# A change to a kernel

A Trainium2 kernel in raw Bass. Each change is traced through the code before it is run; then its result is given, and at the end why.

## The inputs

From the reference program:

~~~python
D_MODEL = 1024
BATCH = 1
SEQ = 1024
DEPTH = 1
N_MIXERS = 2
N_SB_LAYERS = (DEPTH + N_MIXERS - 1) // N_MIXERS
N_NSA_LAYERS = DEPTH // N_MIXERS
N_HEADS = 16
HEAD_DIM = 64
MIX_WIDTH = N_HEADS * HEAD_DIM
N_KV_HEADS = 4
GROUP = N_HEADS // N_KV_HEADS
SB_IN = 3 * MIX_WIDTH
NSA_IN = MIX_WIDTH + 6 * N_KV_HEADS * HEAD_DIM + 3 * N_HEADS
D_FF = ((8 * D_MODEL + 2) // 3 + 255) // 256 * 256
PLE_DIM = 256
Q_BLOCK = 128
REL_BUCKETS = 32
REL_MAX_DIST = 128
CMP_LEN = 32
CMP_STRIDE = 16
CMP_HIDDEN = 256
SEL_LEN = 64
SEL_TOPK = 16
WINDOW = 512
FORCED_SCORE = 100.0
EPS = 1e-6
_first_inputs = first_inputs
_narrow_inputs = first_inputs
EXPAND = 2
D_INNER = EXPAND * D_MODEL
D_CONV = D_INNER // 2
D_RET = D_INNER - D_CONV
RET_HEADS = 4
RET_QK_DIM = 256
RET_V_DIM = D_RET // RET_HEADS
CONV_WIDTH = 31
CHUNK = 128
ROPE_BASE = 10000.0
NORM_EPS = 1e-6
N_IN = 3 * D_CONV + 2 * RET_HEADS * RET_QK_DIM + 2 * D_RET
_first_inputs_2 = second_inputs
CHUNK_3 = 64
def setup_inputs(seed=0):
    out = dict(first_inputs(seed))
    for name, value in second_inputs(seed + 1).items():
        if name != "x":
            out[name + "_2"] = value
    for name, value in third_inputs(seed + 2).items():
        if name != "x":
            out[name + "_3"] = value
    return out
def setup_inputs(seed=0):
    import zlib
    import numpy as np
    out = dict(_drawn_inputs(seed))
    spreads = {}
    factors = {'conv_b_3': 2.71, 'ple_norm_w_3': 4.004}
    for name, (base, spread) in spreads.items():
        noise = np.random.default_rng([zlib.crc32(name.encode()), seed]).standard_normal(out[name].shape)
        drawn = base * np.exp(spread * noise) if base else spread * noise
        out[name] = __import__('jax').numpy.asarray(drawn.astype(out[name].dtype))
    for name, factor in factors.items():
        out[name] = (out[name] * factor).astype(out[name].dtype)
    return out
~~~

## The kernel

This version passes the check below. Parts that the changes do not touch are left out, as marked.

~~~python
from contextlib import ExitStack
import numpy as np
import concourse.bass as bass
from concourse import mybir
P = 128
D = 1024
KT = D // P
T = 1024
HALF = T // 2
F32 = mybir.dt.float32
F32R = mybir.dt.float32r
ACT = mybir.ActivationFunctionType
# ... lines 13 to 21 left out
RET_HEADS, RET_DIM = 4, 256
# ... lines 23 to 47 left out
for _name, _n, _dp, _du in PHASES:
# ... lines 49 to 68 left out
        for key in keys:
# ... lines 70 to 78 left out
        for key in keys:
# ... lines 80 to 84 left out
ATTN_UNIT, ATTN_PANEL, ATTN_FREED, ATTN_START, ATTN_FILLS, ATTN_END = attention_order()
# ... lines 86 to 94 left out
for _key in TURN_ORDER:
# ... lines 96 to 101 stand in the diff
PANEL_UNITS = {
# ... lines 103 to 111 left out
for _name in ("gate1", "s5_u", "xbc_first", "s5_z", "ssd_z", "xbc", "ssd_out", "gate3"):
    PANEL_UNITS[_name] = [2, 4]
COLS, _c = {}, 0
for _name, _n in [
    ("norm_mix", 8), ("norm_ffn", 8), ("norm_ple", 8), ("final_norm", 8),
    ("norm_g_2", 8), ("final_g_2", 8), ("norm_w_3", 8), ("ple_norm_w_3", 8), ("final_norm_w_3", 8),
    ("c_2", 8), ("ada_b_2", 24), ("conv_w_2", 8 * CONV_TAPS), ("conv_b_2", 8),
    ("conv_ln_g_2", 8), ("conv_ln_b_2", 8), ("ret_gn_g_2", 8), ("ret_gn_b_2", 8),
    ("conv_w_3", 16 * SSD_TAPS), ("conv_b_3", 16), ("s5_b_glu_3", 8), ("ssd_norm_w_3", 8),
# ... lines 121 to 126 left out
MOD_AFTER = {"ffn_first": {1: (0, 0), 2: (0, 1)}, "ffn": {1: (1, 0), 2: (1, 1), 7: (2, 0), 8: (2, 1)}}
# ... lines 128 to 138 stand in the diff
    def __add__(self, n):
# ... lines 140 to 147 left out
def units(name, i=None):
    return Count(i, UNITS[name], UNIT0[name])
def panels(name, i=None):
    return Count(i, PANELS[name], PANEL0[name])
def build(nc, ins, out, last=None):
# ... lines 153 to 157 left out
    with ctx:
        sems = {}
        def S(name):
            if name not in sems:
                sems[name] = ctx.enter_context(nc.semaphore(name))
            return sems[name]
        def sb(name, shape, dt=F32, stack=ctx):
            return stack.enter_context(nc.sbuf_tensor(name, shape, dt))
        def dram(name, shape):
            return nc.dram_tensor(name, shape, F32, kind="Internal").ap()
        banks = [ctx.enter_context(nc.psum_tensor(f"bank{b}", [P, 512], F32)) for b in range(8)]
# ... lines 169 to 176 left out
        mod = sb("mod", [P, 24])
        modg = sb("modg", [P, KT])
        eps = sb("eps", [P, 1])
# ... lines 180 to 182 left out
        dt = sb("dt", [P, CHUNKS, SSD_HEADS])
# ... lines 184 to 189 stand in the diff
        with ExitStack() as st:
            cf = sb("cf", [P, KT, 2], F32, st)
            ch = sb("ch", [P, KT, 2], F32R, st)
            cl = sb("cl", [P, KT, 2], F32R, st)
        dec = sb("dec", [P, 3, CHUNKS, SSD_HEADS])
        s5c = sb("s5c", [P, 12, S5_PAIRS])
        s5p = sb("s5p", [P, 2, S5_TAU + 1, S5_PAIRS])
        M = {name: mats[:, i, :] for i, name in enumerate(MATS)}
        def col(name, i, n=1):
            return cols[:, COLS[name][0] + i:COLS[name][0] + i + n]
        def norm_buffers(stack):
            return dict(sq=sb("sq", [P, 2, T], F32, stack), hn=sb("hn", [P, 4, HALF], F32, stack))
# ... lines 202 to 207 stand in the diff
            vtok = sb("vtok", [P, 2, CHUNKS, 2 * P], F32, st)
# ... lines 209 to 234 left out
        with ExitStack() as st:
# ... lines 236 to 238 left out
            gates = sb("gates", [P, 2, T], F32, st)
# ... lines 240 to 255 left out
        with ExitStack() as st:
# ... lines 257 to 259 left out
            cv = sb("cv", [P, KT, T], F32, st)
# ... lines 261 to 302 left out
        conv_spill = dram("conv_spill", [KT, P, T])
# ... lines 304 to 312 left out
        for th, i in ret_steps:
# ... lines 314 to 345 left out
        def ret_unit(kind, hd):
            return units("ret") + RET_UNIT[kind, hd]
# ... lines 348 to 449 left out
        def _(pe):
# ... lines 451 to 503 left out
            def s5_inputs(n):
# ... lines 505 to 508 left out
                for p in range(4):
                    for c in range(2):
                        for par in range(2):
                            rows = slice(par * S5_N, (par + 1) * S5_N)
                            mm = nc.tensor.matmul(banks[4 + c][rows, p * P:(p + 1) * P], w1[:, n % 2, c, p, rows],
                                                  u5[:, 8 * n + 2 * p + par, :], start=True, stop=True,
                                                  skip_group_check=True)
# ... lines 516 to 524 left out
            def s5_outputs(n):
# ... lines 526 to 530 left out
                for q in range(8):
                    rows = slice(q % 2 * S5_N, (q % 2 + 1) * S5_N)
                    for c in range(2):
                        mm = nc.tensor.matmul(banks[4 + q % 2][:, q // 2 * P + 1:(q // 2 + 1) * P],
                                              pb[rows, c, q // 2, :, :], s5[rows, c, 4 * n + q // 2, 0:S5_BLOCKS - 1],
# ... lines 536 to 548 stand in the diff
                    mm = nc.tensor.matmul(banks[bank + c // 4][:, c % 4 * P:(c % 4 + 1) * P],
                                          rv[:, row, c:c + 1].broadcast_to([P, P]), M["ident"], start=True, stop=True)
# ... lines 551 to 557 stand in the diff
                    norm_spread(name, 1, 2, "norm_spread")
            def out_two(unit, panel, high, low, norm=None, second=None):
# ... lines 560 to 791 left out
                        mm = nc.tensor.matmul(banks[2 + th][:, :], M["ones"], ot[:, m, th * HALF:(th + 1) * HALF],
                                              start=m == 0, stop=m == 1)
# ... lines 794 to 799 left out
                        mm = nc.tensor.matmul(banks[4][:, c:c + 1], qr[:, m, c * P:(c + 1) * P], M["ones"][:, 0:1],
                                              start=m == 0 and c == 0, stop=m == 1, skip_group_check=True)
# ... lines 802 to 831 left out
                    nc.tensor.matmul(banks[2 + th][:, :], M["ones"], acc[:, th * HALF:(th + 1) * HALF],
                                     start=True, stop=True).then_inc(S("mean_sum"), 1)
# ... lines 834 to 888 left out
                    nc.tensor.matmul(banks[seg_banks[q]][:, :], M["after"],
                                     mt[:, 4 * q:4 * q + 4, :].rearrange("p h t -> p (h t)"),
                                     start=True, stop=True).then_inc(S("seg_done"), 1)
# ... lines 892 to 917 left out
            def ssd_sums(c):
                pe.wait_ge(S("state_ready"), c + 2)
                pe.wait_ge(S("ssd_square"), c + 1)
                for g in range(SSD_GROUPS):
                    for m in range(2):
                        mm = nc.tensor.matmul(banks[7][:, g:g + 1], sq2[:, (2 * g + m) * P:(2 * g + m + 1) * P],
                                              M["ones"][:, 0:1], start=g == 0 and m == 0, stop=m == 1,
                                              skip_group_check=True)
# ... lines 926 to 963 left out
        def _(act):
            A = nc.scalar.activation
            def load_functions(table_set):
                act.add_instruction(mybir.InstLoadActFuncSet(
                    name=nc.get_next_instruction_name(), act_func_set_id=table_set, engine=act.engine,
                    ins=[], outs=[]))
# ... lines 970 to 991 stand in the diff
            def norm_high(name, i, mode="split"):
                th, k = i // KT, i % KT
                t, x = slice(th * HALF, (th + 1) * HALF), nb["hn"][:, i % 4, :]
                act.wait_ge(S("norm_scaled"), SPLIT0[name] + i + 1)
                if mode == "silu":
                    A(x, x, ACT.Silu, bias=col("conv_ln_b_2", k)).then_inc(S("norm_silu"), 1)
# ... lines 998 to 1003 left out
            def norm_highs(name, mode="split"):
                for i in range(2 * KT):
                    norm_high(name, i, mode)
# ... lines 1007 to 1020 stand in the diff
            act.wait_ge(S("c_ready"), 2)
# ... lines 1022 to 1033 stand in the diff
                    return
                if kind == "q":
                    if i >= 2:
                        act.wait_ge(S("scores_ready"), parts_before(8 * (i - 1)))
                    produced(act, a_unit(key))
                    A(qT[:, i % 2, u * HALF:(u + 1) * HALF], banks[u][:, :], ACT.Copy, scale=HEAD_DIM ** -0.5
                      ).then_inc(S(f"bank_free{u}"), 1)
                else:
                    if i >= 2:
                        act.wait_ge(S("value_done"), 16 * (i - 1))
                    produced(act, a_unit(key))
                    A(vtok[:, i % 2, 2 * u:2 * u + 2, :], banks[u % 2][:, :].rearrange("p (c n) -> p c n", n=2 * P),
                      ACT.Copy).then_inc(S(f"bank_free{u % 2}"), 1)
            def sigmoids(g, c):
# ... lines 1048 to 1051 left out
                for a in range(2):
                    n = parts_before(g, c) + a
                    if g >= 2:
                        act.wait_ge(S("at_full"), parts_before(g - 2, min(c, len(parts(g - 2)) - 1)) + a + 1)
# ... lines 1056 to 1059 left out
            def take_turned(g, c):
# ... lines 1061 to 1065 left out
                for a in range(2):
# ... lines 1067 to 1073 stand in the diff
            for g in range(STEPS):
# ... lines 1075 to 1090 left out
            if "ffn_first" in run:
# ... lines 1092 to 1107 left out
                def load_mod(n):
                    src = ins["mod_w"][n if isinstance(n, int) else bass.ds(n, 1)]
                    if not isinstance(n, int):
                        src = src.rearrange("o p x -> (o p) x")
                    act.dma_start(rawm[:, :, :].rearrange("p k n -> p (k n)"), src).then_inc(S("mod_in"), 16)
                act.wait_ge(S("norm_low"), SPLIT0["ffn"] + 2 * KT)
# ... lines 1114 to 1125 left out
            def side_take(name, norm):
                for m in range(2 * KT):
# ... lines 1128 to 1131 left out
                    if m >= 4:
# ... lines 1133 to 1148 stand in the diff
                    for th in range(2):
                        evicted(act, units("ffn_last") + (2 * k + th))
                    norm_square("ple", k)
# ... lines 1152 to 1158 stand in the diff
                act.wait_ge(S("conv_done"), CONV_DONE[n])
                act.dma_start(conv_spill[n], cout[:, n % 2, :] if n < KT - 1 else last_acc[:, :]
                              ).then_inc(S(f"conv_stored{n % 2}"), 16)
            def convolution(n):
# ... lines 1163 to 1170 left out
                if n == 1:
                    act.wait_ge(S("norm_low"), SPLIT0["first_final"] + 2 * KT)
                    act.dma_start(tabs[:, :, :], ins["rope"][0]).then_inc(S("tabs_in"), 16)
# ... lines 1174 to 1194 left out
            def retention(n):
# ... lines 1196 to 1216 left out
                for m in range(2):
                    A(qr[:, m, :], ot[:, m, :], ACT.Square).then_inc(S("o_square"), 1)
# ... lines 1219 to 1222 left out
                A(rv[:, 0, :], banks[4][:, 0:CHUNKS], ACT.Sqrt, bias=eps[:, 0:1], scale=1.0 / RET_DIM
                  ).then_inc(S("r_root"), 1)
# ... lines 1225 to 1230 stand in the diff
                        act.wait_ge(S("ry_done"), n * 4 + (2 * th + m + 1))
                        A(rh[:, m, t], ot[:, m, t], ACT.Copy).then_inc(S("rh_ready"), 1)
                    if n + 1 < RET_HEADS:
# ... lines 1234 to 1239 stand in the diff
                conv_store(KT - 2)
                for n in range(RET_HEADS):
# ... lines 1242 to 1251 stand in the diff
                act.wait_ge(S("norm_low"), SPLIT0["conv_ln"] + 2 * KT)
# ... lines 1253 to 1266 left out
                last = turn_unit("pw", "out", 3)
# ... lines 1268 to 1274 stand in the diff
                    n = i
                    unit = units(name, None if isinstance(i, int) else i)
# ... lines 1277 to 1443 left out
            if "glu" in run:
# ... lines 1445 to 1484 left out
                act.dma_start(pf[:, :, :], ins["p3"]).then_inc(S("side_in"), 16)
                side_high(2)
                last = turn_unit("glu", "out", 3)
                for k in range(KT):
                    for th in range(2):
                        evicted(act, last + (2 * k + th))
                    norm_square("ple3", k)
# ... lines 1492 to 1498 stand in the diff
        @block.vector
        def _(dve):
            V = nc.vector
            steps_done = 0
            def link(ins):
                nonlocal steps_done
# ... lines 1505 to 1514 stand in the diff
                link(V.tensor_tensor(rv[:, 2, :], rv[:, 1, :], rv[:, 1, :], ALU.mult))
                V.tensor_tensor(rv[:, 2, :], rv[:, 2, :], banks[4][:, KT:KT + CHUNKS], ALU.mult
                                ).then_inc(S("norm_second"), 1)
                dve.wait_ge(S("norm_root"), n + 2)
                link(V.reciprocal(rv[:, 4, :], rv[:, 3, :]))
                V.tensor_tensor(rv[:, 5, :], rv[:, 4, :], rv[:, 1, :], ALU.mult).then_inc(S("norm_inv"), 1)
            def norm_split(name, gain, mode="split", src=h):
                hn, n0 = nb["hn"], SPLIT0[name]
                spread = 2 * INV0[name]
                def scale(i):
# ... lines 1525 to 1527 left out
                    if i >= 4:
                        dve.wait_ge(S("norm_low"), n0 + i - 3)
                    V.scalar_tensor_tensor(hn[:, i % 4, :], src[:, k, th * HALF:(th + 1) * HALF], gain(k),
                                           banks[2 + th][:, :], ALU.mult, ALU.mult).then_inc(S("norm_scaled"), 1)
                def low(i):
# ... lines 1533 to 1540 left out
                    mm.then_inc(S("norm_low"), 1)
# ... lines 1542 to 1554 left out
            def gain(name):
                return lambda k: col(name, k)
            def side_low(n):
# ... lines 1558 to 1564 stand in the diff
                    for th in range(2):
                        t = slice(th * HALF, (th + 1) * HALF)
                        produced(dve, unit + (2 * n + th))
                        if gates is None:
                            V.tensor_tensor(h[:, n, t], banks[th][:, :], h[:, n, t], ALU.add
                                            ).then_inc(S(f"bank_free{th}"), 1)
# ... lines 1571 to 1577 stand in the diff
            def complex_product(link, out, x, y, tmp, conj=False, last=None):
# ... lines 1579 to 1583 left out
                if conj:
                    V.scalar_tensor_tensor(out[1], tmp[0], -1.0, tmp[1], ALU.mult, ALU.subtract).then_inc(last, 1)
                else:
                    link(TT(out[1], tmp[0], tmp[1], ALU.add))
            def s5_coefficients():
                k = [s5c[:, j, :] for j in range(12)]
                dve.wait_ge(S("s5_act"), 1)
                link(TT(k[4], k[0], k[3], ALU.mult))
                link(TT(k[6], k[1], k[3], ALU.mult))
                link(V.tensor_scalar(k[9], k[6], 1.0 / TURN, ROUND, ALU.mult, ALU.add))
                link(V.tensor_scalar(k[9], k[9], ROUND, None, ALU.subtract))
                for part in TURN_PARTS:
                    link(V.scalar_tensor_tensor(k[6], k[9], -part, k[6], ALU.mult, ALU.add))
                link(V.tensor_scalar(k[6], k[6], float(np.float32(np.pi)), -float(np.float32(np.pi)),
                                     ALU.min, ALU.max))
                V.tensor_copy(k[10], k[6]).then_inc(S("s5_angles"), 1)
                dve.wait_ge(S("s5_act"), 4)
                link(TT(k[8], k[8], k[8], ALU.mult))
                link(V.tensor_scalar(k[8], k[8], -2.0, 1.0, ALU.mult, ALU.add))
                pr, pi = s5p[:, 0], s5p[:, 1]
                link(V.memset(pr[:, 0, :], 1.0))
                link(V.memset(pi[:, 0, :], 0.0))
                link(TT(pr[:, 1, :], k[5], k[8], ALU.mult))
                link(TT(pi[:, 1, :], k[5], k[7], ALU.mult))
                for j in range(2, S5_TAU + 1):
                    complex_product(link, (pr[:, j, :], pi[:, j, :]), (pr[:, j - 1, :], pi[:, j - 1, :]),
                                    (pr[:, 1, :], pi[:, 1, :]), (k[9], k[10]))
                link(TT(k[9], k[0], k[0], ALU.mult))
                link(TT(k[10], k[1], k[1], ALU.mult))
                link(TT(k[9], k[9], k[10], ALU.add))
                link(V.reciprocal(k[11], k[9]))
                link(V.tensor_scalar(k[3], pr[:, 1, :], -1.0, None, ALU.add))
                link(TT(k[4], k[3], k[0], ALU.mult))
                link(TT(k[5], pi[:, 1, :], k[1], ALU.mult))
                link(TT(k[4], k[4], k[5], ALU.add))
                link(TT(k[5], pi[:, 1, :], k[0], ALU.mult))
                link(TT(k[6], k[3], k[1], ALU.mult))
# ... lines 1621 to 1631 stand in the diff
                    if i >= 2:
                        dve.wait_ge(S("scores_ready"), parts_before(8 * (i - 1)))
                    produced(dve, a_unit(key))
                    V.tensor_copy(kT[:, i % 2, u * HALF:(u + 1) * HALF], banks[u][:, :]
                                  ).then_inc(S(f"bank_free{u}"), 1)
                elif kind in ("out", "half"):
                    n, t = u // 2, slice(u % 2 * HALF, (u % 2 + 1) * HALF)
                    produced(dve, a_unit(key))
                    V.tensor_tensor(h[:, n, t], banks[u % 2][:, :], h[:, n, t], ALU.add
                                    ).then_inc(S(f"bank_free{u % 2}"), 1)
            def weights(g):
# ... lines 1643 to 1649 left out
                for a in range(2):
# ... lines 1651 to 1657 stand in the diff
                j, half = g // 8, g % 8 // 4
                weights(g + 1)
                for key in ATTN_FILLS[g, 0] + ATTN_FILLS[g, 1]:
                    attn_take(key)
                if g % 4 == 3:
                    dve.wait_ge(S("oh_ready"), g // 4 + 1)
                    V.tensor_tensor(ol[:, j % 2, half * HALF:(half + 1) * HALF], banks[5][:, :],
                                    oh[:, j % 2, half * HALF:(half + 1) * HALF].bitcast(F32), ALU.subtract
# ... lines 1666 to 1671 stand in the diff
# ... lines 1672 to 1682 left out
                def hidden_low(gh_before, parity, m):
                    for th in range(2):
                        dve.wait_ge(S("gh_ready"), gh_before + (2 * m + th + 1))
                        V.tensor_tensor(gl[:, parity, m, th * HALF:(th + 1) * HALF], gt[:, th, :],
                                        gh[:, parity, m, th * HALF:(th + 1) * HALF].bitcast(F32),
                                        ALU.subtract).then_inc(S("gl_ready"), 1)
                def modulation(n):
# ... lines 1690 to 1699 left out
                    V.tensor_reduce(m_, mdiag[:, :, :], mybir.AxisListType.X, ALU.add).then_inc(S("mod_step"), 1)
                    dve.wait_ge(S("mod_step"), n * 3 + 2)
                    V.tensor_tensor(m_, m_, b_, ALU.add).then_inc(S("mod_step"), 1)
# ... lines 1703 to 1707 left out
                with dve.Fori(0, TURNS["ffn"]) as i:
# ... lines 1709 to 1715 left out
# ... lines 1716 to 1723 stand in the diff
                    V.tensor_tensor(sg[:, m % 2, :], sg[:, m % 2, :], side[:, m // 2, t], ALU.mult
                                    ).then_inc(S("gated"), 1)
# ... lines 1726 to 1736 stand in the diff
                                       ).then_inc(S("gg_ready"), 1)
                dve.wait_ge(S("gg_ready"), 1)
                V.tensor_tensor(gg[:, :], modg[:, :], col("final_norm", 0, 8), ALU.mult).then_inc(S("gg_ready"), 1)
# ... lines 1740 to 1743 left out
                dve.wait_ge(S("norm_low"), SPLIT0["first_final"] + 2 * KT)
# ... lines 1745 to 1758 left out
            def conv_tap(n, k, acc, out):
                for th in range(2):
# ... lines 1761 to 1763 left out
                    if k == 0:
# ... lines 1765 to 1767 left out
                        V.tensor_scalar(o, a_in, w, col("conv_b_2", n), ALU.mult, ALU.add).then_inc(S("conv_step"), 1)
                        continue
                    dve.wait_ge(S("conv_step"), n * CONV_STEPS + (2 * k - 1 + th))
                    if k < CONV_TAPS - 1:
                        V.scalar_tensor_tensor(o, a_in, w, o, ALU.mult, ALU.add).then_inc(S("conv_step"), 1)
                    else:
                        if 2 <= n < KT - 1:
                            dve.wait_ge(S(f"conv_stored{n % 2}"), n // 2 * 16)
                        V.scalar_tensor_tensor(out(th), a_in, w, o, ALU.mult, ALU.add).then_inc(S("conv_done"), 1)
# ... lines 1777 to 1782 left out
            if "conv" in run:
                for n in range(KT - 1):
                    conv_input(n)
                    for k in range(CONV_TAPS):
# ... lines 1787 to 1792 stand in the diff
                    u0 = ret_unit("qk", n) + 4 * x
# ... lines 1794 to 1837 left out
                for th in range(2):
# ... lines 1839 to 1842 left out
                    for m in range(2):
                        dve.wait_ge(S("r_scaled"), n * 4 + (2 * th + m + 1))
                        V.scalar_tensor_tensor(ot[:, m, t], ot[:, m, t], col("ret_gn_b_2", 2 * n + m), rg[:, m, t],
                                               ALU.add, ALU.mult).then_inc(S("ry_done"), 1)
                for th in range(2):
                    t = slice(th * HALF, (th + 1) * HALF)
                    for m in range(2):
# ... lines 1850 to 1879 stand in the diff
                        for th in range(2):
                            t = slice(th * HALF, (th + 1) * HALF)
# ... lines 1882 to 2137 left out
            if "glu" in run:
                dve.wait_ge(S("h_back"), 16)
                for k in range(KT):
                    for th in range(2):
                        t = slice(th * HALF, (th + 1) * HALF)
                        produced(dve, units("ssd_out") + (2 * k + th))
                        TT(h[:, k, t], banks[th][:, :], h[:, k, t], ALU.add).then_inc(S(f"bank_free{th}"), 1)
                    dve.wait_ge(S("yg_high"), k + 1)
                    TT(y5l[:, k, :], yg[:, k % 2, :], y5h[:, k, :].bitcast(F32), ALU.subtract
                       ).then_inc(S("yg_low"), 1)
# ... lines 2148 to 2154 stand in the diff
                        for th in range(2):
# ... lines 2156 to 2168 left out
                               ).then_inc(S("vl_ready"), 1)
# ... lines 2170 to 2176 stand in the diff
# ... lines 2177 to 2180 left out
def lay_out(a):
    def tiles(w):
# ... lines 2183 to 2201 left out
    for key in sorted(ATTN_PANEL, key=lambda key: ATTN_PANEL[key]):
# ... lines 2203 to 2217 left out
    for kind, hd in RET_ORDER:
        parts = {"qk": (3, 4), "v": (5,), "out": ()}[kind]
# ... lines 2220 to 2246 left out
        elif name in ("dt_bias_3", "A_log_3", "ssd_D_3"):
# ... lines 2248 to 2293 left out
~~~

## The check

Each version is built for the chip and then run in the instruction-level simulator with its race detector on. The run must end, and the outputs must be finite and agree with the reference within bounds. A version can fail by a data race, a semaphore race, a deadlock, NaN or inf, wrong values, a read of memory that it has not written, or a refusal by the build. The simulator fills memory that was never written with NaN and refuses most reads of bytes that still belong to an earlier tile.

## Change 1, to the kernel above

~~~diff
--- before.py
+++ after.py
@@ -96,6 +96,7 @@
     _u = sum({"in": 4, "out": 16}[k] for k, _ in TURN_UNIT)
     TURN_UNIT[_key], TURN_PANEL[_key] = _u, len(TURN_FREED)
     TURN_FREED += [_u + n for n in {"in": [2, 4], "out": [8, 16]}[_key[0]]]
+CONV_LOADS = [2, 4, 0, 6]
 CONV_DONE = [2 * (n + 1) for n in range(KT)]
 S5_OUT_AFTER = {n + 7: n for n in range(8)}
 S5_ADD_AFTER = {e + 1: n for e, n in S5_OUT_AFTER.items()}
@@ -128,11 +129,17 @@
 MATS = ["ones", "ident", "after", "upto", "masked"]
 NORMS = [("mix", 1), ("ffn", 1), ("ple", 1), ("first_final", 2), ("conv_ln", 1), ("second_final", 2), ("ple3", 1),
          ("last_final", 1)]
-SQUARES_OF = dict(NORMS)
-SQUARES0, ROOT0, INV0, SPLIT0 = {}, {}, {}, {}
+NORMS_OF = dict(NORMS)
+ADDED_TILES = {"mix": 8, "conv_ln": 6, "ffn": 6, "ple": 6, "first_final": 6, "second_final": 4, "ple3": 6, "last_final": 6}
+SUMS_OF = {_name: KT - ADDED_TILES.get(_name, 1) + 1 for _name, _ in NORMS}
+SQUARES0, SUMMED0, ADDED0, ROOT0, INV0, SPLIT0 = {}, {}, {}, {}, {}, {}
 for _i, (_name, _n) in enumerate(NORMS):
-    SQUARES0[_name] = KT * sum(n for _, n in NORMS[:_i])
+    SQUARES0[_name] = KT * _i
+    SUMMED0[_name] = sum(SUMS_OF[m] for m, _ in NORMS[:_i])
+    ADDED0[_name] = sum(ADDED_TILES[m] * n - 1 for m, n in NORMS[:_i] if m in ADDED_TILES)
     ROOT0[_name], INV0[_name], SPLIT0[_name] = sum(n for _, n in NORMS[:_i]), _i, 2 * KT * _i
+def squares_added(name, k):
+    return ADDED0[name] + (2 * k + 1 if NORMS_OF[name] == 2 else k)
 class Count:
     def __init__(self, i, c, b):
         self.i, self.c, self.b = i, c, b
@@ -184,6 +191,7 @@
         da = sb("da", [P, CHUNKS, SSD_HEADS])
         with ExitStack() as st:
             rv = sb("rv", [P, 6, CHUNKS], F32, st)
+            gs = sb("gs", [P, 2, 2, KT], F32, st)
             gg = sb("gg", [P, KT], F32, st)
         dtmp = sb("dtmp", [P, CHUNKS, SSD_HEADS])
         expA = sb("expA", [P, SSD_HEADS])
@@ -202,6 +210,8 @@
         with ExitStack() as st:
             nb = norm_buffers(st)
         acc = nb["hn"][:, 0:2, :].rearrange("p a t -> p (a t)")
+        acc2 = nb["hn"][:, 2:4, :].rearrange("p a t -> p (a t)")
+        second_no = {"first_final": 0, "second_final": 1}
         with ExitStack() as st:
             qT = sb("qT", [P, 2, T], F32, st)
             kT = sb("kT", [P, 2, T], F32, st)
@@ -536,13 +546,25 @@
                                               start=c == 0, stop=c == 1, skip_group_check=True)
                 mm.then_inc(S("s5_carried"), 1)
             def norm_sum(name, k):
-                for j in range(SQUARES_OF[name]):
-                    n = SQUARES_OF[name] * k + j
-                    pe.wait_ge(S("norm_square"), SQUARES0[name] + n + 1)
+                last_added = ADDED_TILES.get(name, 1) - 1
+                if k < last_added:
+                    return
+                n = NORMS_OF[name]
+                ones = M["ones"][:, 0:1]
+                if k == last_added > 0:
+                    pe.wait_ge(S("norm_added"), squares_added(name, k))
+                    parts = [(acc, ones, slice(0, KT)), (acc2, ones, slice(KT, 2 * KT))][:n]
+                else:
+                    pe.wait_ge(S("norm_square"), SQUARES0[name] + k + 1)
+                    weights = ones if n == 1 else gs[:, second_no[name], :, k]
+                    parts = [(nb["sq"][:, k % 2, :], weights, slice(0, n * KT))]
+                for a, (x, weights, to) in enumerate(parts):
+                    sums = banks[4][:, to].rearrange("p (n c) -> p n c", c=KT)
                     for c in range(CHUNKS):
-                        mm = nc.tensor.matmul(banks[4][:, KT * j + c:KT * j + c + 1], nb["sq"][:, n % 2, c * P:(c + 1) * P],
-                                              M["ones"][:, 0:1], start=k == 0 and c == 0 and j == 0, stop=k == KT - 1, skip_group_check=True)
-                    mm.then_inc(S("norm_summed"), 1)
+                        mm = nc.tensor.matmul(sums[:, :, c], x[:, c * P:(c + 1) * P], weights,
+                                              start=k == last_added and c == 0 and a == 0, stop=k == KT - 1,
+                                              skip_group_check=True)
+                mm.then_inc(S("norm_summed"), 1)
             def norm_spread(name, row, bank, sem):
                 pe.wait_ge(S("norm_inv"), INV0[name] + 1)
                 for c in range(CHUNKS):
@@ -551,7 +573,7 @@
                     if c % 4 == 3:
                         mm.then_inc(S(sem), 1)
             def norm_end(name):
-                if SQUARES_OF[name] == 2:
+                if NORMS_OF[name] == 2:
                     norm_spread(name, 5, 2, "norm_spread")
                     norm_spread(name, 1, 5, "keep_spread")
                 else:
@@ -970,22 +992,23 @@
             def side_high(n):
                 act.wait_ge(S("side_in"), 16 * n)
                 A(ph[:, :, :], pf[:, :, :], ACT.Copy).then_inc(S("ph_ready"), 1)
-            def norm_square(name, k, src=h, gain=None):
-                for j in range(SQUARES_OF[name]):
-                    n = SQUARES_OF[name] * k + j
-                    if n >= 2:
-                        act.wait_ge(S("norm_summed"), SQUARES0[name] + n - 1)
-                    if j == 0:
-                        i = A(nb["sq"][:, n % 2, :], src[:, k, :], ACT.Square)
-                    else:
-                        i = A(nb["sq"][:, n % 2, :], src[:, k, :], ACT.Square, scale=gain(k))
-                    i.then_inc(S("norm_square"), 1)
+            def norm_square(name, k, src=h):
+                if k == 0 and name in ADDED_TILES:
+                    act.wait_ge(S("norm_low"), SPLIT0[name])
+                    A(acc[:, :], src[:, k, :], ACT.Square).then_inc(S("norm_square"), 1)
+                    return
+                added = ADDED_TILES.get(name, 0)
+                if k >= 2 and 1 <= k - 2 < added:
+                    act.wait_ge(S("norm_added"), squares_added(name, k - 2))
+                elif k >= 2:
+                    act.wait_ge(S("norm_summed"), SUMMED0[name] + max(k - 1 - max(added - 1, 0), 0))
+                A(nb["sq"][:, k % 2, :], src[:, k, :], ACT.Square).then_inc(S("norm_square"), 1)
             def norm_root(name):
                 A(rv[:, 4, 0:1], eps[:, 0:1], ACT.Sqrt)
-                act.wait_ge(S("norm_summed"), SQUARES0[name] + KT * SQUARES_OF[name])
+                act.wait_ge(S("norm_summed"), SUMMED0[name] + SUMS_OF[name])
                 A(rv[:, 0, :], banks[4][:, 0:CHUNKS], ACT.Sqrt, bias=eps[:, 0:1], scale=1.0 / D
                   ).then_inc(S("norm_root"), 1)
-                if SQUARES_OF[name] == 2:
+                if NORMS_OF[name] == 2:
                     act.wait_ge(S("norm_second"), sum(n == 2 and ROOT0[m] <= ROOT0[name] for m, n in NORMS))
                     A(rv[:, 3, :], rv[:, 2, :], ACT.Sqrt, bias=eps[:, 0:1], scale=1.0 / D
                       ).then_inc(S("norm_root"), 1)
@@ -1007,14 +1030,8 @@
             act.dma_start(cols[:, :], ins["cols"]).then_inc(S("setup"), 16)
             act.dma_start(mats[:, :, :], ins["mats"]).then_inc(S("setup"), 16)
             for k in range(0, KT, 2):
-                act.dma_start(h[:, k:k + 2, :], ins["x"][:, k:k + 2, :]).then_inc(S(f"x_in{k // 2}"), 16)
+                act.dma_start(h[:, k:k + 2, :], ins["x"][:, k:k + 2, :]).then_inc(S(f"pair_in{k // 2}"), 16)
             act.dma_start(s5c[:, 0:3, :], ins["s5_small"]).then_inc(S("s5_small_in"), 16)
-            act.wait_ge(S("eps"), 1)
-            for k in range(KT):
-                act.wait_ge(S(f"x_in{k // 2}"), 16)
-                norm_square("mix", k)
-            norm_root("mix")
-            norm_highs("mix")
             act.wait_ge(S("setup"), 32)
             for m in range(2):
                 A(cf[:, :, m], col("c_2", 0, KT), ACT.Silu).then_inc(S("c_ready"), 1)
@@ -1022,12 +1039,12 @@
             A(ch[:, :, :], cf[:, :, :], ACT.Copy).then_inc(S("c_ready"), 1)
             A(identr[:, :], M["ident"], ACT.Copy)
             A(maskr[:, :], M["masked"], ACT.Copy).then_inc(S("maskr_ready"), 1)
-            act.wait_ge(S("s5_small_in"), 16)
-            A(s5c[:, 3, :], s5c[:, 2, :], ACT.Exp).then_inc(S("s5_act"), 1)
-            act.wait_ge(S("s5_angles"), 1)
-            A(s5c[:, 5, :], s5c[:, 4, :], ACT.Exp).then_inc(S("s5_act"), 1)
-            A(s5c[:, 7, :], s5c[:, 6, :], ACT.Sin).then_inc(S("s5_act"), 1)
-            A(s5c[:, 8, :], s5c[:, 6, :], ACT.Sin, scale=0.5).then_inc(S("s5_act"), 1)
+            act.wait_ge(S("eps"), 1)
+            for k in range(KT):
+                act.wait_ge(S(f"pair_in{k // 2}"), 16)
+                norm_square("mix", k)
+            norm_root("mix")
+            norm_highs("mix")
             def attn_take(key):
                 kind, i, u = key
                 if kind not in ("q", "v"):
@@ -1067,7 +1084,15 @@
                     n = parts_before(g, c) + a
                     act.wait_ge(S("at_full"), n + 1)
                     A(at_[:, a, c * HALF:c * HALF + w], banks[6 + n % 2][:, :w], ACT.Copy).then_inc(S("at_ready"), 1)
-            for key in ATTN_START:
+            for key in ATTN_START[:2]:
+                attn_take(key)
+            act.wait_ge(S("s5_small_in"), 16)
+            A(s5c[:, 3, :], s5c[:, 2, :], ACT.Exp).then_inc(S("s5_act"), 1)
+            act.wait_ge(S("s5_angles"), 1)
+            A(s5c[:, 5, :], s5c[:, 4, :], ACT.Exp).then_inc(S("s5_act"), 1)
+            A(s5c[:, 7, :], s5c[:, 6, :], ACT.Sin).then_inc(S("s5_act"), 1)
+            A(s5c[:, 8, :], s5c[:, 6, :], ACT.Sin, scale=0.5).then_inc(S("s5_act"), 1)
+            for key in ATTN_START[2:]:
                 attn_take(key)
             for g in range(2):
                 sigmoids(g, 0)
@@ -1133,16 +1158,16 @@
                         norm_high(norm, m - 4)
                 for i in range(2 * KT - 4, 2 * KT):
                     norm_high(norm, i)
-            def gate_take(name, g, norm, gain):
+            def gate_take(name, g, norm):
                 for m in range(2 * KT):
                     produced(act, units(name) + m)
                     if m >= 2:
                         act.wait_ge(S("h_added"), 16 * g + m - 1)
                     A(sg[:, m % 2, :], banks[m % 2][:, :], ACT.Sigmoid).then_inc(S(f"bank_free{m % 2}"), 1)
                     if m % 2 and m >= 3:
-                        norm_square(norm, m // 2 - 1, gain=gain)
+                        norm_square(norm, m // 2 - 1)
                 act.wait_ge(S("h_added"), 16 * g + 16)
-                norm_square(norm, KT - 1, gain=gain)
+                norm_square(norm, KT - 1)
                 norm_root(norm)
             if "side1" in run:
                 for k in range(KT):
@@ -1152,7 +1177,7 @@
                 norm_root("ple")
                 side_take("side1", "ple")
             if "gate1" in run:
-                gate_take("gate1", 0, "first_final", lambda k: col("final_norm", k))
+                gate_take("gate1", 0, "first_final")
             if "conv" in run:
                 norm_highs("first_final", "mod")
             def conv_store(n):
@@ -1225,6 +1250,11 @@
                 if n == 0:
                     act.wait_ge(S("conv_stored0"), KT // 2 * 16)
                     act.wait_ge(S("conv_stored1"), (KT // 2 - 1) * 16)
+                if n == RET_HEADS - 1:
+                    act.wait_ge(S("conv_stored1"), KT // 2 * 16)
+                    for k in CONV_LOADS[:3]:
+                        act.dma_start(cv[:, k:k + 2, :], conv_spill[k:k + 2].rearrange("k p t -> p k t")
+                                      ).then_inc(S(f"pair_in{k // 2}"), 16)
                 for th in range(2):
                     t = slice(th * HALF, (th + 1) * HALF)
                     for m in range(2):
@@ -1234,6 +1264,11 @@
                         ret_v(n + 1, 1, th)
                 if n + 1 < RET_HEADS:
                     act.dma_start(tabs[:, :, :], ins["rope"][n + 1]).then_inc(S("tabs_in"), 16)
+                else:
+                    act.wait_ge(S("rl_ready"), n * 2 + 2)
+                    k = CONV_LOADS[3]
+                    act.dma_start(cv[:, k:k + 2, :], conv_spill[k:k + 2].rearrange("k p t -> p k t")
+                                  ).then_inc(S(f"pair_in{k // 2}"), 16)
             if "ret" in run:
                 for half in range(2):
                     ret_v(0, half)
@@ -1242,10 +1277,8 @@
                     retention(n)
             if "pw" in run:
                 all_evicted(act, "ret")
-                act.wait_ge(S("conv_stored1"), KT // 2 * 16)
-                act.dma_start(cv[:, :, :], conv_spill.rearrange("k p t -> p k t")).then_inc(S("cv_in"), 16)
-                act.wait_ge(S("ln_centered"), 2 * KT)
                 for k in range(KT):
+                    act.wait_ge(S("ln_centered"), 2 * k + 2)
                     norm_square("conv_ln", k, cv)
                 norm_root("conv_ln")
                 norm_highs("conv_ln", "silu")
@@ -1268,7 +1301,7 @@
                 for k in range(KT):
                     for th in range(2):
                         evicted(act, last + (2 * k + th))
-                    norm_square("second_final", k, gain=lambda k: col("final_g_2", k))
+                    norm_square("second_final", k)
                 norm_root("second_final")
             def spill_tiles(name, first, func, permuted=False):
                 for i in turns(act, 4):
@@ -1492,7 +1525,7 @@
                 norm_root("ple3")
                 side_take("side3", "ple3")
             if "gate3" in run:
-                gate_take("gate3", 1, "last_final", None)
+                gate_take("gate3", 1, "last_final")
             for k in range(KT):
                 act.wait_ge(S("h_final"), 2 * k + 2)
                 act.dma_start(out[:, k, :], h[:, k, :]).then_inc(S("stored"), 16)
@@ -1505,10 +1538,26 @@
                 steps_done += 1
                 ins.then_inc(S("vector_step"), 1)
                 dve.wait_ge(S("vector_step"), steps_done)
+            def norm_add(name, k):
+                if k >= ADDED_TILES[name]:
+                    return
+                dve.wait_ge(S("norm_square"), SQUARES0[name] + k + 1)
+                if k:
+                    dve.wait_ge(S("norm_added"), squares_added(name, k - 1))
+                    V.tensor_tensor(acc[:, :], acc[:, :], nb["sq"][:, k % 2, :], ALU.add
+                                    ).then_inc(S("norm_added"), 1)
+                if NORMS_OF[name] == 2:
+                    weight = gs[:, second_no[name], 1, k:k + 1]
+                    if k:
+                        mm = V.scalar_tensor_tensor(acc2[:, :], nb["sq"][:, k % 2, :], weight, acc2[:, :], ALU.mult,
+                                                    ALU.add)
+                    else:
+                        mm = V.tensor_scalar(acc2[:, :], acc[:, :], weight, None, ALU.mult)
+                    mm.then_inc(S("norm_added"), 1)
             def norm_inverse(name):
                 n = ROOT0[name]
                 dve.wait_ge(S("norm_root"), n + 1)
-                if SQUARES_OF[name] == 1:
+                if NORMS_OF[name] == 1:
                     V.reciprocal(rv[:, 1, :], rv[:, 0, :]).then_inc(S("norm_inv"), 1)
                     return
                 link(V.reciprocal(rv[:, 1, :], rv[:, 0, :]))
@@ -1558,7 +1607,7 @@
                 dve.wait_ge(S("ph_ready"), n)
                 V.tensor_tensor(pl[:, :, :], pf[:, :, :], ph[:, :, :].bitcast(F32), ALU.subtract
                                 ).then_inc(S("pl_ready"), 1)
-            def add_tiles(unit, gates=None, half_way=None):
+            def add_tiles(unit, gates=None, half_way=None, norm=None, then=None):
                 for n in range(KT):
                     if n == KT // 2 and half_way is not None:
                         half_way()
@@ -1571,7 +1620,19 @@
                         else:
                             V.scalar_tensor_tensor(h[:, n, t], banks[th][:, :], gates(n), h[:, n, t],
                                                    ALU.mult, ALU.add).then_inc(S(f"bank_free{th}"), 1)
+                    if norm is not None and n:
+                        norm_add(norm, n - 1)
+                    if then is not None:
+                        then(n)
             dve.wait_ge(S("setup"), 32)
+            link(V.memset(gs[:, :, 0, :], 1.0))
+            for n, name in enumerate(["final_norm", "final_g_2"]):
+                link(V.tensor_tensor(gs[:, n, 1, :], col(name, 0, KT), col(name, 0, KT), ALU.mult))
+            dve.wait_ge(S("c_ready"), 3)
+            V.tensor_tensor(cl[:, :, :], cf[:, :, :], ch[:, :, :].bitcast(F32), ALU.subtract
+                            ).then_inc(S("cl_ready"), 1)
+            for k in range(KT):
+                norm_add("mix", k)
             norm_inverse("mix")
             norm_split("mix", gain("norm_mix"))
             TT = V.tensor_tensor
@@ -1621,11 +1682,6 @@
                 link(TT(k[5], k[5], k[6], ALU.subtract))
                 link(TT(k[0], k[4], k[11], ALU.mult))
                 link(TT(k[1], k[5], k[11], ALU.mult))
-            dve.wait_ge(S("s5_small_in"), 16)
-            s5_coefficients()
-            dve.wait_ge(S("c_ready"), 3)
-            V.tensor_tensor(cl[:, :, :], cf[:, :, :], ch[:, :, :].bitcast(F32), ALU.subtract
-                            ).then_inc(S("cl_ready"), 1)
             def attn_take(key):
                 kind, i, u = key
                 if kind == "k":
@@ -1651,7 +1707,11 @@
                     dve.wait_ge(S("scanned"), 2 * g + a + 1)
                     V.tensor_tensor(ab[:, g % 2, a, 0:w - 1], ab[:, g % 2, a, 0:w - 1], fb[:, g % 2, a, 1:w], ALU.mult
                                     ).then_inc(S("a_ready"), 1)
-            for key in ATTN_START:
+            for key in ATTN_START[:4]:
+                attn_take(key)
+            dve.wait_ge(S("s5_small_in"), 16)
+            s5_coefficients()
+            for key in ATTN_START[4:]:
                 attn_take(key)
             weights(0)
             for g in range(STEPS):
@@ -1666,6 +1726,8 @@
                                     ).then_inc(S("ol_ready"), 1)
             for key in ATTN_END:
                 attn_take(key)
+                if key[2] % 2 and key[2] >= 3:
+                    norm_add("ffn", key[2] // 2 - 1)
             if "ffn_first" in run:
                 norm_inverse("ffn")
                 norm_split("ffn", gain("norm_ffn"))
@@ -1716,8 +1778,8 @@
                     add_tiles(unit + 32)
                     hidden_low(i * 8 + 8, 0, 1)
                 modulation(MOD_BATCHES - 1)
-                add_tiles(units("ffn_last"))
-            def gate_add(name, g):
+                add_tiles(units("ffn_last"), norm="ple")
+            def gate_add(name, g, norm):
                 for m in range(2 * KT):
                     t = slice(m % 2 * HALF, (m % 2 + 1) * HALF)
                     evicted(dve, units(name) + m)
@@ -1726,11 +1788,13 @@
                     dve.wait_ge(S("gated"), 16 * g + m + 1)
                     V.tensor_tensor(h[:, m // 2, t], h[:, m // 2, t], sg[:, m % 2, :], ALU.add
                                     ).then_inc(S("h_added"), 1)
+                    if m % 2 and m >= 3:
+                        norm_add(norm, m // 2 - 1)
             if "side1" in run:
                 norm_inverse("ple")
                 norm_split("ple", gain("norm_ple"))
             if "gate1" in run:
-                gate_add("gate1", 0)
+                gate_add("gate1", 0, "first_final")
             if "conv" in run:
                 dve.wait_ge(S("mod_step"), 3 * MOD_BATCHES)
                 V.scalar_tensor_tensor(modg[:, :], mod[:, 8:16], 1.0, col("norm_g_2", 0, 8), ALU.add, ALU.mult
@@ -1787,6 +1851,17 @@
                         conv_tap(n, k, lambda th: banks[2 + th][:, :],
                                  lambda th: cout[:, n % 2, th * HALF:(th + 1) * HALF])
                 conv_input(KT - 1)
+            def conv_total(n):
+                tiles = [k + m for k in CONV_LOADS for m in range(2)]
+                if n + 1 == KT:
+                    return
+                dve.wait_ge(S(f"pair_in{tiles[n + 1] // 2}"), 32)
+                if n == 0:
+                    V.tensor_tensor(acc[:, :], cv[:, tiles[0], :], cv[:, tiles[1], :], ALU.add
+                                    ).then_inc(S("mean_acc"), 2)
+                    return
+                dve.wait_ge(S("mean_acc"), n + 1)
+                V.tensor_tensor(acc[:, :], acc[:, :], cv[:, tiles[n + 1], :], ALU.add).then_inc(S("mean_acc"), 1)
             def retention(n):
                 dve.wait_ge(S("tabs_in"), n * 16 + 16)
                 for x, dst in enumerate((qr, kr)):
@@ -1850,30 +1925,27 @@
                         dve.wait_ge(S("rh_ready"), n * 4 + (2 * th + m + 1))
                         mm = V.tensor_tensor(rl[:, m, t], ot[:, m, t], rh[:, m, t].bitcast(F32), ALU.subtract)
                     mm.then_inc(S("rl_ready"), 1)
-                add_tiles(ret_unit("out", n), lambda n: mod[:, 16 + n:17 + n])
+                add_tiles(ret_unit("out", n), lambda n: mod[:, 16 + n:17 + n], then=conv_total if n == RET_HEADS - 1 else None)
             if "ret" in run:
                 for n in range(RET_HEADS):
                     retention(n)
             if "pw" in run:
-                dve.wait_ge(S("cv_in"), 16)
-                V.tensor_tensor(acc[:, :], cv[:, 0, :], cv[:, 1, :], ALU.add).then_inc(S("mean_acc"), 2)
-                for k in range(2, KT):
-                    dve.wait_ge(S("mean_acc"), k)
-                    V.tensor_tensor(acc[:, :], acc[:, :], cv[:, k, :], ALU.add
-                                    ).then_inc(S("mean_acc"), 1)
-                for th in range(2):
-                    dve.wait_ge(S("mean_sum"), th + 1)
-                    for k in range(KT):
+                for k in range(KT):
+                    for th in range(2):
+                        if k == 0:
+                            dve.wait_ge(S("mean_sum"), th + 1)
                         c_ = cv[:, k, th * HALF:(th + 1) * HALF]
                         V.scalar_tensor_tensor(c_, banks[2 + th][:, :], -1.0 / D, c_, ALU.mult, ALU.add
                                                ).then_inc(S("ln_centered"), 1)
+                    if k:
+                        norm_add("conv_ln", k - 1)
                 dve.wait_ge(S("ln_centered"), 2 * KT)
                 norm_inverse("conv_ln")
                 norm_split("conv_ln", gain("conv_ln_g_2"), "silu", cv)
                 for kind, i in TURN_ORDER:
                     unit = turn_unit("pw", kind, i)
                     if kind == "out":
-                        add_tiles(unit, lambda n: mod[:, 16 + n:17 + n])
+                        add_tiles(unit, lambda n: mod[:, 16 + n:17 + n], norm="second_final" if i == 3 else None)
                         continue
                     dve.wait_ge(S("cg_in"), i * 16 + 16)
                     for m in range(2):
@@ -2148,7 +2220,8 @@
                 for kind, i in TURN_ORDER:
                     unit = turn_unit("glu", kind, i)
                     if kind == "out":
-                        add_tiles(unit, half_way=(lambda: side_low(2)) if i == 3 else None)
+                        add_tiles(unit, half_way=(lambda: side_low(2)) if i == 3 else None,
+                                  norm="ple3" if i == 3 else None)
                         continue
                     dve.wait_ge(S("z5_in"), 16 * (i + 1))
                     for m in range(2):
@@ -2170,7 +2243,7 @@
                 norm_inverse("ple3")
                 norm_split("ple3", gain("ple_norm_w_3"))
             if "gate3" in run:
-                gate_add("gate3", 1)
+                gate_add("gate3", 1, "last_final")
                 norm_inverse("last_final")
                 dve.wait_ge(S("norm_spread"), 2 * INV0["last_final"] + 2)
                 for k in range(KT):
~~~

### Trace

1. The diff, hunk by hunk.
- Constants: CONV_LOADS, ADDED_TILES, SUMS_OF; new SQUARES0, SUMMED0, ADDED0.
- SBUF: `gs` [P,2,2,KT] between `rv` and `gg`; `acc2` views `hn[:,2:4]`.
- PE `norm_sum`: one summed tile, or `acc`/`acc2`, into bank 4.
- ACT `norm_square`: tile 0 goes to `acc`, the others to `sq`.
- ACT and DVE start: `x_in` becomes `pair_in`; silu, `cl` and the S5 coefficients move.
- DVE `norm_add`, semaphore `norm_added`, called from add_tiles, gate_add, ATTN_END, mix and conv_ln.
- `cv` loads move into the last retention head; the mean is summed in `conv_total`.

2. Do the `norm_added` bases match the increments? With one norm, k=0 gives none and k=1..A-1 give one each, A-1 in all. With two, k=0 gives one and every later k two, 2A-1 in all. `ADDED0` sums `ADDED_TILES[m] * n - 1`, which agrees. For first_final (A=6), k=0 reaches base+1, k=1 base+3, k=5 base+11; `squares_added` gives 2k+1. The bases agree.

3. Do the summed counts match? `mm.then_inc(S("norm_summed"), 1)` now fires once per call that does not return early. Mix: k=7 only, SUMS_OF 1. A=6: k=5,6,7, which is 3. A=4: k=3..7, which is 5. `norm_root` waits SUMMED0+SUMS_OF. Squares are one per k, so `SQUARES0 = KT * _i` is right.

4. Is a `sq` slot overwritten while live? For A=6, k=2 writes slot 0; its wait is SUMMED0+0, and this norm has not used slot 0, since tile 0 went to `acc`. k=3 waits for added(1), and k=7 for added(5). For A=4, k=6 waits SUMMED0+2: sums 3 and 4 are done, so slot 0 is free; k=7 waits for 3. k=1 has no wait of its own, but ACT already waited `norm_low >= SPLIT0[name]` at k=0, after the preceding norm's sums. Slots are closed.

5. Is `acc` free when tile 0 lands? That same wait puts all 16 low splits of every earlier norm behind it, and the DVE low split follows the reads of `hn`. `acc2` is first written after DVE waits `SQUARES0+1`, hence after the same point. The next `hn` writes come in norm_split after norm_spread, which follows norm_inv, norm_root and the last norm_summed, so PE has finished with both views.

6. Is DVE reading its own output too early? For k=1 of a double norm, `norm_added` base+1 is waited, so `acc2 = acc * weight` is complete before `acc` changes. At k=2, base+3 covers both accumulators. The Trainium skill (VectorE page) says DRAIN does not make a same-engine read-after-write safe, and here a semaphore stands in each place.

7. Bank 4 flags. For first_final k=5, c=0, a=0 has `start`; 8 columns are overwritten, then a=1 writes columns 8..15 with bits clear. At k=6 each matmul outputs `sums[:, :, c]`, [P,2] at columns c and c+8, and accumulates. The Trainium skill (PSUM page) says a matmul without first_mm overwrites where bits are clear and adds where set; one start clears the whole bank, so no group clears another. `gs[:, s, :, k]` is [P,2], the row pair (1, g²); the same sums as before. `lhsT` is [P,128]. Shapes fit and fp32 is kept.

8. Who writes `gs`? DVE after `setup >= 32`, with three `link` calls that wait for completion. PE reads it at k=6 after waiting on `norm_added` at k=5, so it is ordered. `gs` sits in a closed stack, under later allocations beginning with `dtmp`. Could `dtmp` be written before second_final reads gs? `rv` and `gg` shared that place already. `dtmp` belongs to the third program by name, after second_final; its writers are left out. No printed write conflicts.

9. Start order. ACT does silu, ch, then mix; DVE waits `c_ready >= 3` before mix adds. ACT needs only setup there, so there is no cycle. ATTN_START: ACT takes [:2], then S5, and waits `s5_angles`; DVE takes [:4], then S5. The third and fourth units each need a bank released by one of the first two, and between them the engines serve all four before S5. ACT's later v takes wait for DVE's angles only. No cycle.

10. `conv_total`, tiles [2,3,4,5,0,1,6,7]. n=0 waits pair_in1 >= 32 and increments by 2; n=1 waits mean_acc 2 and pair_in2; n=5 and n=6 wait pair_in3; n=7 returns. Total 2+6=8=KT, the old total. `pair_in` got 16 from x, awaited by ACT before the second DMA, so 32 is the full second load. DRAM: conv_stored0 >= 64 at head 0, conv_stored1 >= 64 at head 3 before the loads.

11. Does `cv` overwrite live retention buffers? Pairs 2, 4, 0 load before the rh loop at head 3, pair 6 after `rl_ready >= 8`. By then ot and rg reads are complete, leaving rh and rl for PE. The address map of the retention buffers is left out; the split order 2,4,0 then 6 fits a pair aliasing ot/rg. `acc` in that phase likewise depends on left-out addresses.

12. conv_ln: does ACT overwrite `acc` before PE's mean reads it? ACT waits `ln_centered >= 2`; its two writes follow mean_sum 1 and 2, both matmuls over `acc`. Closed. ACT square k needs 2k+2; DVE norm_add(k-1) follows centering of k, so neither blocks the other.

13. Deadlock between add_tiles and PE. DVE evicts tile n, then does norm_add(n-1), which needs ACT's square of n-1, needing only eviction of n-1 and added(n-3). Last trips: n=6 adds tile 5; n=7 returns at once for A=6. PE's norm_sum(5) must therefore be issued after tile 6's matmuls. Its call sites in out_two are left out. In gates ACT itself squares tile m//2-1 only after tile m//2's sigmoid, so there a lag of one already exists.

14. ATTN_END: u=3 adds tile 0, u=13 adds 5, u=15 returns. `acc` may alias kT; the last out units come after all scores on PE, and ACT squares only after their eviction.

15. Every printed count, slot and wait closes. The riskiest new access is ACT's write of `acc` at tile 0, closed against the earlier norms' use of `hn` by `act.wait_ge(S("norm_low"), SPLIT0[name])` and, for conv_ln, against PE's mean by `ln_centered`. The remaining risk is left-out aliasing or PE placement, meaning a race or a deadlock. The forecast is that it passes.

Verdict before the run: it passes the check (chance of passing: 75 in 100).

### Result

The version passed the check. It also gave the right result on a Trainium2 chip.

## Why change 1 passed

A near version failed with a semaphore race:

~~~text
SemaphoreRace: DVE (I-24270) waits for semaphore $223 cv_in >= 16, which can be met by Activation (I-19580) (incremented it to 16) and also by Activation (I-19592) (incremented it to 64): on hardware the wait may pass after either.
~~~

From that version to this one:

~~~diff
--- before.py
+++ after.py
@@ -1031,5 +1031,5 @@
             act.dma_start(mats[:, :, :], ins["mats"]).then_inc(S("setup"), 16)
             for k in range(0, KT, 2):
-                act.dma_start(h[:, k:k + 2, :], ins["x"][:, k:k + 2, :]).then_inc(S(f"x_in{k // 2}"), 16)
+                act.dma_start(h[:, k:k + 2, :], ins["x"][:, k:k + 2, :]).then_inc(S(f"pair_in{k // 2}"), 16)
             act.dma_start(s5c[:, 0:3, :], ins["s5_small"]).then_inc(S("s5_small_in"), 16)
             act.wait_ge(S("setup"), 32)
@@ -1042,5 +1042,5 @@
             act.wait_ge(S("eps"), 1)
             for k in range(KT):
-                act.wait_ge(S(f"x_in{k // 2}"), 16)
+                act.wait_ge(S(f"pair_in{k // 2}"), 16)
                 norm_square("mix", k)
             norm_root("mix")
@@ -1255,5 +1255,5 @@
                     for k in CONV_LOADS[:3]:
                         act.dma_start(cv[:, k:k + 2, :], conv_spill[k:k + 2].rearrange("k p t -> p k t")
-                                      ).then_inc(S("cv_in"), 16)
+                                      ).then_inc(S(f"pair_in{k // 2}"), 16)
                 for th in range(2):
                     t = slice(th * HALF, (th + 1) * HALF)
@@ -1269,5 +1269,5 @@
                     k = CONV_LOADS[3]
                     act.dma_start(cv[:, k:k + 2, :], conv_spill[k:k + 2].rearrange("k p t -> p k t")
-                                  ).then_inc(S("cv_in"), 16)
+                                  ).then_inc(S(f"pair_in{k // 2}"), 16)
             if "ret" in run:
                 for half in range(2):
@@ -1856,5 +1856,5 @@
                 if n + 1 == KT:
                     return
-                dve.wait_ge(S("cv_in"), 16 * ((n + 1) // 2 + 1))
+                dve.wait_ge(S(f"pair_in{tiles[n + 1] // 2}"), 32)
                 if n == 0:
                     V.tensor_tensor(acc[:, :], cv[:, tiles[0], :], cv[:, tiles[1], :], ALU.add
~~~

The easiest place to break is the split load of `cv`. Four DMAs now replace one, and `conv_total` consumes them in the order 2,3,4,5,0,1,6,7. Each load increments its own `pair_in{k // 2}`, and `dve.wait_ge(S(f"pair_in{tiles[n + 1] // 2}"), 32)` names that pair.

The 32 is exact: the load of `x` gave 16, which ACT met at `act.wait_ge(S(f"pair_in{k // 2}"), 16)` long before it issued the second DMA on that semaphore. So one DMA at a time counts on each semaphore.

The near version put all four loads on `cv_in` and waited `16 * ((n + 1) // 2 + 1)`, which is 16 at n=0. The message says that DVE (I-24270) waiting for 16 can be met by I-19580, which raised it to 16, and by I-19592, which raised it to 64. The latter is likely the fourth load, since 4 × 16 = 64.

The rule stands in the message and in the Trainium skill's DMA page: engines of one DMA finish independently, so with two in flight on one semaphore a count may be filled by the later one while the earlier has not landed. That page saw stale data on trn2 that way. The near version on a chip: not run.

The trace in hindsight. Step 10 decided it: it traced the tile order, the per-pair semaphore and the awaited first 16. It did not say that a shared semaphore would fail, and step 15 named the write of `acc` as the riskiest access instead.

Step 13 is false in "needing only eviction of n-1 and added(n-3)": that holds for n from 4. Square 0 waits `norm_low`, square 1 has no buffer wait, and square 2 waits `norm_summed`. In step 14, u=3 adds nothing: `norm_add` at k=0 of a single norm only waits for the square, which ACT has written to `acc`.

Step 8 (writers of `dtmp`), step 9 (contents of `ATTN_START`), step 11 (addresses of the retention buffers), step 13 (call sites of `norm_sum`) and step 14 (keys of `ATTN_END`) rested on left-out lines. The pass settles them for the run made.

To carry over. When one DMA is split into several that a consumer awaits one by one, check that no two in flight count on the same awaited semaphore, and that a reused semaphore's earlier count was waited for before the new DMA is issued.
